# A change to a kernel

A Trainium2 kernel in raw Bass. Each change is traced through the code before it is run; then its result is given, and at the end why.

## The inputs

From the reference program:

~~~python
D_MODEL = 1024
BATCH = 1
SEQ = 1024
DEPTH = 2
DEC_BATCH = 1
DEC_SEQ = 32
PAST_LEN = 128
CHUNK = 64
N_META = 16
HEAD_DIM = 64
N_HEADS = 8
N_KV_HEADS = 2
N_GROUPS = N_HEADS // N_KV_HEADS
IDX_HEADS = 4
IDX_DIM = 64
ROT_DIM = HEAD_DIM // 4
ROPE_THETA = 500000.0
CONV_DIM = D_MODEL // 2
CONV_WIDTH = 3
D_FF = 4 * D_MODEL
TOPK_MAX = 256
Q_BLOCK = 128
EPS = 1e-6
Q_COLS = N_HEADS * HEAD_DIM
KV_COLS = N_KV_HEADS * HEAD_DIM
END_Q = Q_COLS
END_K = END_Q + KV_COLS
END_V = END_K + KV_COLS
END_IQ = END_V + IDX_HEADS * IDX_DIM
END_IK = END_IQ + IDX_DIM
END_IW = END_IK + IDX_HEADS
END_CB = END_IW + CONV_DIM
END_CC = END_CB + CONV_DIM
END_CX = END_CC + CONV_DIM
END_GA = END_CX + D_MODEL
D_IN = END_GA + D_MODEL
kernel_name = "hybrid_dsa_shortconv_stream_step"
_drawn_inputs = setup_inputs
def setup_inputs(seed: int = 0) -> dict:
    key = jax.random.key(seed)
    ks = jax.random.split(key, 16)
    f32 = jnp.float32
    def nrm(k, shape, scale):
        return jax.random.normal(k, shape, f32) * scale
    return {
        "x_prompt": nrm(ks[0], (BATCH, SEQ, D_MODEL), 1.0),
        "x_sample": nrm(ks[1], (DEC_BATCH, DEC_SEQ, D_MODEL), 1.0),
        "cache_k": nrm(ks[2], (DEPTH, DEC_BATCH, PAST_LEN, N_KV_HEADS, HEAD_DIM), 1.0),
        "cache_v": nrm(ks[3], (DEPTH, DEC_BATCH, PAST_LEN, N_KV_HEADS, HEAD_DIM), 1.0),
        "cache_kidx": nrm(ks[4], (DEPTH, DEC_BATCH, PAST_LEN, IDX_DIM), 1.0),
        "state_conv": nrm(ks[5], (DEPTH, DEC_BATCH, CONV_WIDTH - 1, CONV_DIM), 1.0),
        "meta_tokens": nrm(ks[6], (N_META, D_MODEL), 1.0),
        "norm_gains": 1.0 + nrm(ks[7], (DEPTH, 4, D_MODEL), 0.05),
        "w_in": nrm(ks[8], (DEPTH, D_MODEL, D_IN), D_MODEL ** -0.5),
        "conv_w": nrm(ks[9], (DEPTH, CONV_WIDTH, CONV_DIM), CONV_WIDTH ** -0.5),
        "w_attn_out": nrm(ks[10], (DEPTH, Q_COLS, D_MODEL), Q_COLS ** -0.5),
        "w_conv_out": nrm(ks[11], (DEPTH, CONV_DIM, D_MODEL), CONV_DIM ** -0.5),
        "w_o": nrm(ks[12], (DEPTH, D_MODEL, D_MODEL), D_MODEL ** -0.5),
        "w_up": nrm(ks[13], (DEPTH, D_MODEL, D_FF), D_MODEL ** -0.5),
        "w_down": nrm(ks[14], (DEPTH, D_FF, D_MODEL), D_FF ** -0.5),
    }
def setup_inputs(seed=0):
    import zlib
    import numpy as np
    out = dict(_drawn_inputs(seed))
    spreads = {}
    factors = {}
    for name, (base, spread) in spreads.items():
        noise = np.random.default_rng([zlib.crc32(name.encode()), seed]).standard_normal(out[name].shape)
        drawn = base * np.exp(spread * noise) if base else spread * noise
        out[name] = __import__('jax').numpy.asarray(drawn.astype(out[name].dtype))
    for name, factor in factors.items():
        out[name] = (out[name] * factor).astype(out[name].dtype)
    return out
~~~

## The kernel

This version passes the check below. Parts that the changes do not touch are left out, as marked.

~~~python
import numpy as np
import concourse.bass as bass
from concourse import mybir
from contextlib import ExitStack
F32, F32R, U32, BF16 = mybir.dt.float32, mybir.dt.float32r, mybir.dt.uint32, mybir.dt.bfloat16
I32 = mybir.dt.int32
ALU, ACT, AX = mybir.AluOpType, mybir.ActivationFunctionType, mybir.AxisListType
P = 128
D_MODEL, SEQ, DEPTH, DEC_SEQ, PAST = 1024, 1024, 2, 32, 128
CHUNK, N_META, HD, NH, NKV, NIDX, ROT = 64, 16, 64, 8, 2, 4, 16
CONV, D_FF, TOPK_P, TOPK_S, EPS = 512, 4096, 256, 40, 1e-6
GROUP = NH // NKV
KT = D_MODEL // P
META0, NEW0 = SEQ, SEQ + N_META
NTOK = SEQ + N_META + DEC_SEQ
T, NCH = 1074, 3
CW = T // NCH
PAST0, NKEY = NTOK, NTOK + PAST
SPECIAL = SEQ // P
MS = N_META + DEC_SEQ
ORDER = [SPECIAL] + list(range(SPECIAL))
ROWS = [P] * SPECIAL + [MS]
C_IK, C_K, C_V, C_IW = 768, 832, 960, 1088
QC, QG = 1092, 364
# ... lines 25 to 33 left out
EXT = [N_META + P * (i + 1) for i in range(SPECIAL)] + [MS + PAST]
RANKED = [SPECIAL] + list(range(1, SPECIAL))
SC_OFF, MB_OFF = {}, {}
_o = 0
for _t in RANKED:
    SC_OFF[_t] = _o
    _o += EXT[_t]
SC_COLS = _o
_o = 0
for _t in ORDER:
    MB_OFF[_t] = _o
    _o += EXT[_t]
MB_COLS = _o
BIG = 1e30
BITS = 31
def pieces(t):
    if t == SPECIAL:
        return [(0, META0, EXT[t])]
    out, c = [(0, META0, N_META)], N_META
    while c < EXT[t]:
        n = min(512 - c % 512, EXT[t] - c)
# ... lines 55 to 57 left out
def key_tiles(t):
    if t == SPECIAL:
        return [(0, META0, MS, SPECIAL), (MS, PAST0, PAST, SPECIAL + 1)]
    return [(N_META + P * j, P * j, P, j) for j in range(t + 1)] + [(0, META0, N_META, SPECIAL)]
def row_pieces(t):
    return pieces(t) if EXT[t] <= 1024 else [(0, 0, 512), (512, 512, 512)]
NGRP = 9 * NKV
ROW_UNITS = [(i, g) for i in range(NGRP) for g in range(0 if EXT[ORDER[i // NKV]] <= 1024 else -1, GROUP)]
ROW_NO = {u: k for k, u in enumerate(ROW_UNITS)}
NROW = len(ROW_UNITS)
LONG = max(EXT)
CONST_COLS = {"gain": DEPTH * 4 * KT, "convw": DEPTH * 3 * 4, "state": DEPTH * 4 * 2,
              "rcos": 9 * ROT, "rsin": 9 * ROT, "negk": 8, "posk": 8, "adm": EXT[SPECIAL], "ident": P}
def build(nc, d):
    ctx = ExitStack()
    with ctx:
        names = set()
        def sem(name):
            assert name not in names
            names.add(name)
            return ctx.enter_context(nc.semaphore(name))
# ... lines 79 to 84 left out
        def region(nbytes):
            o = top[0]
            top[0] = (o + nbytes + 31) // 32 * 32
            assert top[0] <= nc.sbuf_usable_end, top[0]
            return o
        def at(name, shape, dt, offset):
            return nc.alloc_sbuf_tensor_at(name, shape, dt, offset=offset)
# ... lines 92 to 94 left out
        r_x = region(KT * T * 4 + 160)
        r_a = region(2 * KT * QC * 4)
        r_h = region(2 * KT * T * 4)
        r_q = region(10 * 256 * 4 + 2 * NKEY * 4)
        r_w = region(4 * 1024 * 4)
        X = at("X", [P, KT, T], F32, r_x)
        SC = at("SC", [P, SC_COLS], F32, r_x)
        MB = at("MB", [P, MB_COLS], BF16, r_x + SC_COLS * 4)
        SB = at("SB", [P, QC], F32, r_x + SC_COLS * 4 + MB_COLS * 2 + 32)
        assert SC_COLS * 4 + MB_COLS * 2 + 32 + QC * 4 <= KT * T * 4 + 160
        GA = at("GA", [P, 2, T], F32, r_x)
        GB = at("GB", [P, 2, T], F32, r_x + 2 * ROW)
        MA = at("MA", [P, T], F32, r_x + 4 * ROW)
        MBB = at("MBB", [P, T], F32, r_x + 5 * ROW)
        MM = at("MM", [P, 2, T], F32, r_x + 6 * ROW)
        WQ = at("WQ", [P, 2, KT, QC], F32R, r_a)
        A = at("A", [P, 2, KT, T], F32R, r_a)
        CU = at("CU", [P, 1080], F32, r_a)
        CY = at("CY", [P, T], F32, r_a + 1080 * 4)
        CB = at("CB", [P, T], F32, r_a + 1080 * 4 + ROW)
        CC = at("CC", [P, T], F32, r_a + KT * T * 4)
        GS = at("GS", [P, 2, T], F32, r_a + KT * T * 4 + ROW)
        H = at("H", [P, 2, KT, T], F32R, r_h)
        HN = at("HN", [P, KT, T], F32, r_h + KT * T * 4)
        KS = at("KS", [P, 4, NKEY], F32R, r_h)
# ... lines 120 to 131 stand in the diff
        RS = at("RS", [P, T], F32, r_q + 3 * ROW)
        W = at("W", [P, 2, 2, KT, P], F32R, r_w)
        ST = at("ST", [P, NBLK, P], F32R, r_w)
        R0 = at("R0", [P, EXT[7]], F32, r_w + NBLK * P * 4)
        KH = at("KH", [P, 4, P], F32R, r_w + NBLK * P * 4 + 4160)
        assert NBLK * P * 4 + 4160 + 2048 <= 16384 and EXT[7] * 4 <= 4160
        r_m = r_x + SC_COLS * 4
        R1 = at("R1", [P, EXT[7]], F32, r_m)
        QH = at("QH", [P, NH, P], F32R, r_m + 4160)
        PR = at("PR", [P, 3, PAST], F32, r_m + 4160 + 4096)
# ... lines 142 to 148 stand in the diff
        RAW = own("RAW", [P, 2, QC], F32)
        IQ = own("IQ", [P, 4, P], F32R)
        RT = own("RT", [P, 2, NROT, ROT], F32)
        WI = own("WI", [P, 2, NIDX], F32)
        CST = own("CST", [P, sum(CONST_COLS.values())], F32)
        cst, _c = {}, 0
        for k, n in CONST_COLS.items():
            cst[k] = CST[:, _c:_c + n]
            _c += n
        SQRT = own("SQRT", [P, 1], F32)
        identr = own("identr", [P, P], F32R)
        ones = own("ones", [P, P], F32)
        MEAN = own("MEAN", [P, 3, 9], F32)
# ... lines 162 to 166 left out
        LEAST = own("LEAST", [P, 3 * GROUP], F32)
        TAIL = own("TAIL", [P, GROUP], F32)
        DEN = own("DEN", [P, 3 * GROUP], F32)
        RDEN = own("RDEN", [P, 3 * GROUP], F32)
        CO = own("CO", [P, 4, 4], F32)
        PS = ctx.enter_context(nc.psum_tensor("PS", [P, 8, 512], F32))
        def bank(b, n=3):
            return PS[:, b:b + n, 0:CW]
        def ch(ap):
            return ap.rearrange("p (c n) -> p c n", c=NCH)
        flat = PS[:, :, :].rearrange("p b n -> p (b n)")
# ... lines 178 to 184 left out
        slab_done = sem("slab_done")
        x_stored = sem("x_stored")
        xt_in = [sem("xt_in0"), sem("xt_in1")]
        sq_made, sq_added = sem("sq_made"), sem("sq_added")
        sums_done, std_done, rs_done, rs_bcast, rs_copied, norm_used = (
            sem("sums_done"), sem("std_done"), sem("rs_done"), sem("rs_bcast"), sem("rs_copied"),
            sem("norm_used"))
        h_hi, h_lo = sem("h_hi"), sem("h_lo")
        h2_lo = sem("h2_lo")
        x_new = sem("x_new")
        past_in, past_hi, past_lo = sem("past_in"), sem("past_hi"), sem("past_lo")
        past_stored = sem("past_stored")
        proj_done, sb_copied, roped, st_hi, st_lo = (
# ... lines 198 to 204 stand in the diff
        topk_step = sem("topk_step")
        gates_drained, gates_stored = sem("gates_drained"), [sem("gates_stored0"), sem("gates_stored1")]
# ... lines 207 to 213 stand in the diff
        o_made, o_hi, o_lo = sem("o_made"), sem("o_hi"), sem("o_lo")
        pads_zero, mask0 = sem("pads_zero"), sem("mask0")
        rs_step = sem("rs_step")
        gate_in = [sem("gate_in0"), sem("gate_in1")]
        half_done = sem("half_done")
        half_drained, merge_step, merge_drained, m_hi, m_lo = (
            sem("half_drained"), sem("merge_step"), sem("merge_drained"), sem("m_hi"), sem("m_lo"))
        wo_drained = sem("wo_drained")
        up_scaled = sem("up_scaled")
        up_drained, up_sq, a_hi, a_lo = sem("up_drained"), sem("up_sq"), sem("a_hi"), sem("a_lo")
        acc_zero, down_drained = sem("acc_zero"), sem("down_drained")
        y_out = sem("y_out")
        N_TOPK = 8 + 11 + 11 * BITS + 1 + 8 * 7 + 1
        STEPS = [(a, kv, kt) for a in range(9) for kv in range(NKV) for kt in range(len(key_tiles(ORDER[a])))]
        NU = len(STEPS)
        ENDS = [u + 1 for u, (_, _, kt) in enumerate(STEPS) if u + 1 == NU or STEPS[u + 1][2] == 0]
        block = ctx.enter_context(nc.Block())
        @block.sync
        def _(sp):
            sp.dma_start(CST[:, :], d["consts"]).then_inc(inputs_in, 16)
            for l in range(DEPTH):
                for k in range(KT):
                    sp.wait_ge(raw_split, l * NRAW + k + 1)
                    sp.dma_start(RAW[:, k % 2, :], d["w_qkv"][bass.ds(l * KT + k, 1), :, :]
                                 .rearrange("a p c -> p (a c)")).then_inc(raw_in[k % 2], 16)
                with sp.Fori(0, NSLAB // 2) as g:
                    for s in range(2):
                        sp.wait_ge(raw_split, l * NRAW + KT + g * 2 + s + 1)
                        sp.dma_start(RAW[:, s, 0:KT * P],
                                     d["w_slab"][bass.ds(l * NSLAB + g * 2 + s, 1), :, :]
# ... lines 244 to 254 left out
        def _(g_):
# ... lines 256 to 301 left out
        def _(pe):
# ... lines 303 to 307 left out
            def slab_step(s, b0, act, k, first, last):
                for w, a in ((0, 0), (0, 1), (1, 0)):
                    for c in range(NCH):
                        mm = nc.tensor.matmul(PS[:, b0 + c, 0:CW], W[:, s, w, k, :],
# ... lines 312 to 324 left out
            def sums(n):
                pe.wait_ge(sq_added, (n + 1) * KT)
                for t in range(9):
                    m = ROWS[t] if t < 8 else T - SEQ
                    last = nc.tensor.matmul(PS[0:m, 6, t:t + 1], SS[:, t * P:t * P + m], ones[:, 0:1],
                                            start=True, stop=True)
                last.then_inc(sums_done, 1)
            def broadcast(n, b0=0):
                for t in range(9):
                    pe.wait_ge(rs_done, n * 9 + t + 1)
                    m = ROWS[t] if t < 8 else T - SEQ
# ... lines 336 to 344 left out
            for l in range(DEPTH):
                norm(l * 4)
                pe.wait_ge(rs_copied, (l * 4 + 1) * 2)
                def proj(n, ks=range(KT)):
                    if n >= 9:
                        return
                    t = ORDER[n]
                    m = ROWS[t]
                    if n and 0 in ks:
                        pe.wait_ge(sb_copied, l * 9 + n)
                    for k in ks:
# ... lines 356 to 359 left out
                        for a, w in ((0, 0), (0, 1), (1, 0)):
                            for b in range(3):
                                last = nc.tensor.matmul(PS[0:m, b, 0:QG], H[:, a, k, t * P:t * P + m],
# ... lines 363 to 367 left out
                def turn(n, blocks, b0, evacs):
                    m = ROWS[ORDER[n]]
                    if evacs:
                        pe.wait_ge(turned_out, l * 36 + evacs)
                    for i, blk in enumerate(blocks):
# ... lines 373 to 376 left out
                def scores(n, h):
                    t = ORDER[n]
                    m = ROWS[t]
                    if t not in RANKED:
                        return
                    j = RANKED.index(t)
# ... lines 383 to 425 left out
                            pe.wait_ge(idx_relu, (l + 1) * 32)
                        else:
                            jj, ww = divmod(i - 2, 3)
                            if ww == 0:
                                pe.wait_ge(cc_drained, l * 4 + jj + 1)
                            else:
                                pe.wait_ge(conv_drained, l * 8 + 2 * jj + ww)
                        slab(l, i, i % 2, 3 * (i % 2), H)
                with pe.Fori(0, NGATE // 2) as g:
                    for s in range(2):
                        slab_in(l, S_GATE + g * 2 + s)
                        pe.wait_ge(conv_drained, l * 8 + 7 + s)
                        pe.wait_ge(gates_drained, l * NGATE + g * 2 + s + 1)
# ... lines 439 to 455 stand in the diff
                        if q < 0:
                            pe.wait_ge(tail_masked, (l * NKV + before % NKV + 1) * GROUP)
                        else:
                            pe.wait_ge(masked, (l * NGRP + before) * GROUP + q + 1)
                    c0 = 1024 * (k % 2)
                    if g < 0:
                        units = [(q, N_META * q, META0, N_META) for q in range(GROUP)]
                    else:
                        units = [(g, dst, key, w) for dst, key, w in row_pieces(t)]
                    for q, dst, key, w in units:
                        for x in range(2):
                            last = nc.tensor.matmul(flat[0:m, c0 + dst:c0 + dst + w],
                                                    QS[:, a % 3, GROUP * kv + q, 0:m],
                                                    KS[:, 2 * kv + x, key:key + w],
                                                    start=(x == 0), stop=(x == 1))
                    last.then_inc(logit_done, 1)
                def turn_p(u):
                    a, kv, kt = STEPS[u]
                    t, i = ORDER[a], NKV * a + kv
                    m = ROWS[t]
                    dst, _, w, _ = key_tiles(t)[kt]
                    if u >= 2:
                        pe.wait_ge(pt_made, l * NU + u - 1)
                    for g in range(GROUP):
                        if kt == 0:
                            pe.wait_ge(p_ready, (l * NGRP + i) * GROUP + g + 1)
                        last = nc.tensor.transpose(PS[0:w, 4 + u % 2, g * m:(g + 1) * m],
                                                   prob(i, g)[0:m, dst:dst + w], cst["ident"][0:m, 0:m])
                    last.then_inc(turned_p, 1)
                def values(u):
                    a, kv, kt = STEPS[u]
                    t = ORDER[a]
                    m = ROWS[t]
                    _, _, w, vt = key_tiles(t)[kt]
# ... lines 490 to 496 stand in the diff
                for i, g in ROW_UNITS:
                    if i < 2:
                        logits(i, g)
                turn_p(0)
                for u, (a, kv, kt) in enumerate(STEPS):
                    i, n = NKV * a + kv, len(key_tiles(ORDER[a]))
                    for j, g in ROW_UNITS:
                        if j == i + 2 and min(max(g, 0), n - 1) == kt:
                            logits(j, g)
                    if u + 1 < NU:
                        turn_p(u + 1)
                    values(u)
                with pe.Fori(0, NMERGE // 2) as g:
                    for s in range(2):
                        pe.wait_ge(conv_lo, (l + 1) * 4)
                        pe.wait_ge(masked, (l + 1) * NGRP * GROUP)
# ... lines 513 to 580 left out
        def _(act):
            def copy(out, in_):
                return nc.scalar.activation(out, in_, ACT.Copy)
# ... lines 584 to 587 left out
            def std(n, b0=0):
                nc.scalar.activation(SQRT[:, :], cst["ident"][:, 0:1], ACT.Sqrt).then_inc(act_self, 1)
                act.wait_ge(sums_done, n + 1)
                nc.scalar.activation(MEAN[:, 0, 0:8], PS[:, 6, 0:8], ACT.Copy,
                                     scale=1.0 / D_MODEL, bias=EPS).then_inc(act_self, 1)
                nc.scalar.activation(MEAN[0:T - SEQ, 0, 8:9], PS[0:T - SEQ, 6, 8:9], ACT.Copy,
# ... lines 594 to 597 left out
                copy(RS[:, 0:SEQ], flat[:, b0 * 512:b0 * 512 + SEQ]).then_inc(rs_copied, 1)
                o = CW if b0 else SEQ
                copy(RS[:, SEQ:T], flat[:, o:o + T - SEQ]).then_inc(rs_copied, 1)
            def split_h(l):
                for j in range(KT):
                    act.wait_ge(norm_used, l * 3 * KT + j + 1)
                    copy(H[:, 0, j, :], HN[:, j, :]).then_inc(h_hi, 1)
# ... lines 605 to 614 left out
            act.wait_ge(inputs_in, 16)
            copy(identr[:], cst["ident"][:]).then_inc(consts_ready, 1)
            for s_ in (gates_drained, wo_drained, up_drained):
                act.sem_inc(s_, 2)
            for s_ in (gates_stored[0], gates_stored[1], conv_out):
                act.sem_inc(s_, 16)
            act.sem_inc(x_new, KT)
            for l in range(DEPTH):
                for j in range(KT):
                    act.wait_ge(x_in[j // 2], 16)
                    act.wait_ge(x_new, l * 2 * KT + j + 1)
                    square(l * 4, j)
                for j in range(KT):
# ... lines 628 to 634 stand in the diff
                act.dma_start(PR[:, :, :], d["past_k"][bass.ds(l, 1)].rearrange("a p x n -> p (a x) n"))\
                   .then_inc(past_in, 16)
                act.wait_ge(past_in, (l + 1) * 32)
                copy(IK[:, 0, PAST0:NKEY], PR[:, 0, :]).then_inc(past_hi, 1)
                copy(KH[:, 0:4:2, :], PR[:, 1:3, :]).then_inc(past_hi, 1)
                def relu_scores(n, h):
                    m, t = ROWS[ORDER[n]], ORDER[n]
                    if t not in RANKED:
                        return
                    j = RANKED.index(t)
                    act.wait_ge(idx_done, l * 32 + 4 * j + h + 1)
                    if 4 * j + h >= 2:
                        act.wait_ge(idx_added, l * 32 + 4 * j + h - 1)
                    dst = (R0, R1)[h % 2]
                    nc.scalar.activation(dst[0:m, 0:EXT[t]], flat[0:m, 2560:2560 + EXT[t]], ACT.Relu)\
                        .then_inc(idx_relu, 1)
                def copy_out(n):
                    if n >= 9:
                        return
                    m, nn = ROWS[ORDER[n]], l * 9 + n
                    act.wait_ge(proj_done, nn + 1)
                    if n:
                        act.wait_ge(st_lo, nn * 3)
                        act.wait_ge(wi_copied, nn)
                        act.wait_ge(cache_out, nn * 16)
                        act.wait_ge(v_put, nn)
                    copy(SB[0:m, :].rearrange("p (b c) -> p b c", b=3), PS[0:m, 0:3, 0:QG])\
                        .then_inc(sb_copied, 1)
                def put_v(n):
                    if n >= 9:
# ... lines 665 to 671 stand in the diff
                        return
                    t, m, nn = ORDER[n], ROWS[ORDER[n]], l * 9 + n
                    act.wait_ge(roped, nn + 1)
                    act.dma_start(d["kvi"][bass.ds(l, 1), t * P:t * P + m, :].rearrange("a m c -> (a m) c"),
                                  SB[0:m, C_IK:C_IW]).then_inc(cache_out, 16)
                    if n:
                        act.wait_ge(turned, l * 27 + 3 * n)
                    copy(ST[0:m, 0:12, 0:HD],
                         SB[0:m, 0:C_IK].rearrange("p (h c) -> p h c", c=HD)).then_inc(st_hi, 1)
                    for half in range(2):
                        copy(ST[0:m, 12:18:2, half * HD:(half + 1) * HD],
                             SB[0:m, C_IK:C_V].rearrange("p (h c) -> p h c", c=HD)).then_inc(st_hi, 1)
                copy_out(0)
                act.wait_ge(past_lo, (l + 1) * 2)
                act.dma_start(d["ks_keep"][:, :, PAST0:NKEY], KH[:, :, :].bitcast(F32)).then_inc(past_stored, 16)
                put_v(0)
                stage(0)
                for n, t in enumerate(ORDER):
                    m, nn = ROWS[t], l * 9 + n
# ... lines 691 to 697 left out
                    copy(IQ[:, :, 0:m], PS[:, 3, :].rearrange("p (h n) -> p h n", h=4)[:, :, 0:m])\
                        .then_inc(turned_out, 1)
                    copy(IK[:, :, t * P:t * P + m],
                         PS[:, 4, 0:2 * P].rearrange("p (h n) -> p h n", h=2)[:, :, 0:m])\
# ... lines 702 to 704 left out
                    copy(QH[:, :, 0:m], flat[:, 1536:2560].rearrange("p (h n) -> p h n", h=NH)[:, :, 0:m])\
# ... lines 706 to 712 left out
                    copy(KH[:, :, 0:m], PS[:, 3, :].rearrange("p (h n) -> p h n", h=4)[:, :, 0:m])\
# ... lines 714 to 719 left out
                def conv_hi_copy(j):
                    act.wait_ge(conv_drained, l * 8 + 2 * j + 2)
                    copy(A[:, 0, 4 + j, :], CB[:, :]).then_inc(conv_hi, 1)
                for j in range(4):
# ... lines 724 to 726 left out
                    copy(ch(CC[:, :]), bank(3 * (3 * j % 2))).then_inc(cc_drained, 1)
# ... lines 728 to 731 left out
                act.dma_start(d["conv_o"][bass.ds(l, 1)].rearrange("a p j c -> p (a j) c"), CO[:, :, :])\
                   .then_inc(conv_out, 16)
                with act.Fori(0, NGATE // 2) as g:
                    for s in range(2):
                        act.wait_ge(slab_done, l * NSLAB + S_GATE + g * 2 + s + 1)
                        act.wait_ge(gates_stored[s], (l * 8 + g + 1) * 16)
                        nc.scalar.activation(ch(GS[:, s, :]), bank(3 * s), ACT.Sigmoid)\
                            .then_inc(gates_drained, 1)
                        act.wait_ge(gates_drained, l * NGATE + g * 2 + s + 3)
                        act.dma_start(d["gates"][bass.ds(g * 2 + s, 1), :, :]
                                      .rearrange("a p c -> p (a c)"), GS[:, s, :])\
                            .then_inc(gates_stored[s], 16)
                act.wait_ge(slab_done, l * NSLAB + S_MERGE)
                act.wait_ge(ks_stored, (l + 1) * 9 * 16)
                act.wait_ge(qs_stored, (l + 1) * 9 * 16)
                def q_load(a):
# ... lines 748 to 757 stand in the diff
                    act.wait_ge(o_made, (l * 18 + i + 1) * 2)
                    copy(A[:, 0, 2 * kv:2 * kv + 2, t * P:t * P + m], O2[:, i % 2, :, 0:m]).then_inc(o_hi, 1)
                def exponent(i, g):
                    t, c = ORDER[i // NKV], i % 3 * GROUP + g
                    m, row = ROWS[t], prob(i, g)[0:ROWS[t], 0:EXT[t]]
                    act.wait_ge(masked, (l * NGRP + i) * GROUP + g + 1)
                    nc.scalar.activation(row, row, ACT.Exp, bias=LEAST[0:m, c:c + 1], scale=-1.0,
                                         accum_out=DEN[0:m, c:c + 1]).then_inc(exp_done, 1)
                for g in range(GROUP):
                    exponent(0, g)
                i = 0
                for u, (a, kv, kt) in enumerate(STEPS):
                    t, now = ORDER[a], NKV * a + kv
                    m, w, n = ROWS[t], key_tiles(t)[kt][2], len(key_tiles(t))
                    if kv == 0 and kt == 0 and 0 < a < 7:
                        q_load(a + 2)
# ... lines 774 to 776 left out
                    copy(PT[0:w, u % 3, 0:GROUP * m], PS[0:w, 4 + u % 2, 0:GROUP * m]).then_inc(pt_made, 1)
                    for g in range(GROUP):
# ... lines 779 to 786 left out
                def gate_load(i, s):
                    for buf, i0 in ((GA, 0), (GB, 8)):
                        act.dma_start(buf[:, s, :], d["gates"][bass.ds(i0 + i, 1), :, :]
                                      .rearrange("a p c -> p (a c)")).then_inc(gate_in[s], 16)
                def merge_tile(g, s, more):
                    n = l * NMERGE + g * 2 + s
                    act.wait_ge(merge_step, n + 1)
                    copy(H[:, 0, bass.ds(g * 2 + s, 1), :].rearrange("p a n -> p (a n)"), MM[:, s, :])\
# ... lines 795 to 806 left out
                for s in range(2):
                    n = l * NMERGE + NMERGE - 2 + s
                    act.wait_ge(merge_step, n + 1)
                    copy(H[:, 0, NMERGE - 2 + s, :], MM[:, s, :]).then_inc(m_hi, 1)
                with act.Fori(0, NWO // 2) as g:
                    for s in range(2):
# ... lines 813 to 815 left out
                        copy(X[:, bass.ds(g * 2 + s, 1), :].rearrange("p a (c n) -> p (a c) n", c=NCH),
# ... lines 817 to 819 left out
                for j in range(KT):
                    act.wait_ge(x_new, (l * 2 + 1) * KT + j + 1)
                    nc.scalar.activation(H[:, 0, j, :], X[:, j, :], ACT.Copy,
                                         scale=cst["gain"][:, bass.ds(l * 32 + 16 + j, 1)]).then_inc(h_hi, 1)
# ... lines 824 to 826 left out
                with act.Fori(0, NFB) as b:
                    with act.Fori(0, 4) as g:
                        for s in range(2):
# ... lines 830 to 835 left out
                            copy(A[:, 0, bass.ds(g * 2 + s, 1), :].rearrange("p a n -> p (a n)"),
# ... lines 837 to 846 left out
        def _(dve):
# ... lines 848 to 858 left out
            def inv_rms(n):
# ... lines 860 to 869 left out
                for t in range(9):
                    m = ROWS[t] if t < 8 else T - SEQ
                    V_.tensor_scalar(DN[0:m, t, 0:m], cst["ident"][0:m, 0:m], MEAN[0:m, 2, t:t + 1], 2.0,
                                     ALU.mult, ALU.mult).then_inc(rs_done, 1)
            def scale_row(l, w, j):
                V_.scalar_tensor_tensor(X[:, j, :] if w % 2 else HN[:, j, :], X[:, j, :], cst["gain"][:, bass.ds(l * 32 + w * 8 + j, 1)],
# ... lines 876 to 886 left out
            def lo_row(l, j):
                dve.wait_ge(x_new, (l * 2 + 1) * KT + j + 1)
                dve.wait_ge(h_hi, (l * 2 + 1) * KT + j + 1)
                V_.scalar_tensor_tensor(H[:, 1, j, :], X[:, j, :], cst["gain"][:, bass.ds(l * 32 + 16 + j, 1)],
# ... lines 891 to 898 left out
                    V_.tensor_tensor(X[:, j, :], X[:, j, :], XT[:, j, :], ALU.add).then_inc(x_new, 1)
                    if w == 0 and j:
                        lo_row(l, j - 1)
                if w == 0:
                    lo_row(l, KT - 1)
            V_.memset(MEAN[:, :, :], 1.0)
            V_.memset(CNT[:], 0.0).then_inc(consts_ready, 1)
            for s_ in (a_lo, down_drained):
                dve.sem_inc(s_, 2)
            for s_ in (merge_drained, half_drained):
                dve.sem_inc(s_, 1)
            dve.wait_ge(inputs_in, 16)
            for l in range(DEPTH):
# ... lines 912 to 918 stand in the diff
                                 ALU.subtract).then_inc(past_lo, 1)
                V_.tensor_tensor(KH[:, 1:4:2, :], PR[:, 1:3, :], KH[:, 0:4:2, :].bitcast(F32),
                                 ALU.subtract).then_inc(past_lo, 1)
                def rotate(n):
                    if n >= 9:
                        return
                    t, m, nn = ORDER[n], ROWS[ORDER[n]], l * 9 + n
                    heads = SB[0:m, 0:NROT * HD].rearrange("p (h c) -> p h c", c=HD)
                    cos = cst["rcos"][0:m, t * ROT:(t + 1) * ROT].unsqueeze(1).broadcast_to([m, NROT, ROT])
                    sin = cst["rsin"][0:m, t * ROT:(t + 1) * ROT].unsqueeze(1).broadcast_to([m, NROT, ROT])
                    hr = ROT // 2
                    dve.wait_ge(sb_copied, nn + 1)
                    V_.tensor_tensor(RT[0:m, 0, :, :], heads[:, :, 0:ROT], cos, ALU.mult).then_inc(rope_step, 1)
                    V_.tensor_tensor(RT[0:m, 1, :, 0:hr], heads[:, :, hr:ROT], sin[:, :, 0:hr],
# ... lines 933 to 937 left out
                    V_.tensor_copy(WI[0:m, n % 2, :], SB[0:m, C_IW:QC]).then_inc(wi_copied, 1)
# ... lines 939 to 941 left out
                def lo_parts(n):
                    if n >= 9:
                        return
                    m, nn = ROWS[ORDER[n]], l * 9 + n
                    dve.wait_ge(roped, nn + 1)
                    dve.wait_ge(st_hi, (nn + 1) * 3)
                    V_.tensor_tensor(ST[0:m, 0:12, HD:P], SB[0:m, 0:C_IK].rearrange("p (h c) -> p h c", c=HD),
                                     ST[0:m, 0:12, 0:HD].bitcast(F32), ALU.subtract).then_inc(st_lo, 1)
                    for half in range(2):
                        V_.tensor_tensor(ST[0:m, 13:18:2, half * HD:(half + 1) * HD],
                                         SB[0:m, C_IK:C_V].rearrange("p (h c) -> p h c", c=HD),
                                         ST[0:m, 12:18:2, 0:HD].bitcast(F32), ALU.subtract).then_inc(st_lo, 1)
                def add_scores(n, h):
                    t, m = ORDER[n], ROWS[ORDER[n]]
                    if t not in RANKED:
                        return
                    j = RANKED.index(t)
                    row = SC[0:m, SC_OFF[t]:SC_OFF[t] + EXT[t]]
# ... lines 960 to 962 left out
                    src = (R0, R1)[h % 2][0:m, 0:EXT[t]]
# ... lines 964 to 980 left out
                def by_segment(pick, b0):
                    for c, nb, lo, hi, col in segs:
                        n = nb * (hi - lo)
                        o, x = (ap.rearrange("p (c n) -> p c n", c=nb) for ap in pick(c * CW + lo, col, n))
                        last = V_.tensor_tensor(o, PS[:, b0 + c:b0 + c + nb, lo:hi], x, ALU.mult)
                    return last
                def conv_input(j):
                    st = cst["state"][:, bass.ds(l * 8 + j * 2, 2)]
                    cw = [cst["convw"][:, bass.ds(l * 12 + w * 4 + j, 1)] for w in range(3)]
# ... lines 990 to 1019 left out
                k_ = [0]
                def did(ins):
                    ins.then_inc(topk_step, 1)
                    k_[0] += 1
                def settled():
                    dve.wait_ge(topk_step, l * N_TOPK + k_[0])
                def row(t):
                    return SC[0:ROWS[t], SC_OFF[t]:SC_OFF[t] + EXT[t]]
                dve.wait_ge(idx_added, (l + 1) * 32)
                did(V_.tensor_tensor(row(SPECIAL), row(SPECIAL), cst["adm"][0:MS, :], ALU.add))
                for t in RANKED[1:]:
                    did(V_.memset(SC[0:CHUNK, SC_OFF[t] + EXT[t] - CHUNK:SC_OFF[t] + EXT[t]], -BIG))
                settled()
                def count(c, t, at_least, op):
                    m = ROWS[t]
                    did(V_.tensor_scalar(PASS[0:m, SC_OFF[t]:SC_OFF[t] + EXT[t]], row(t), at_least, cst["negk"][0:m, c:c + 1],
                                         op, ALU.add, accum_out=CNT[0:m, c:c + 1]))
                for c, t in enumerate(RANKED):
# ... lines 1038 to 1046 left out
                for b in range(BITS - 1, -1, -1):
                    did(V_.scalar_tensor_tensor(TC[:], TU[:], 1 << b, TX[:], ALU.bitwise_or, ALU.bitwise_xor))
                    settled()
                    for c, t in enumerate(RANKED):
                        count(c, t, TC[0:ROWS[t], c:c + 1].bitcast(F32), ALU.is_ge)
                    settled()
                    did(V_.tensor_scalar(TC[:], CNT[:], 0.0, float(1 << b), ALU.is_ge, ALU.mult))
                    settled()
                    did(V_.tensor_tensor(TU[:], TU[:], TC[:], ALU.bitwise_or))
                    j, step = divmod(BITS - 1 - b - 1, 3)
                    if b < BITS - 1 and step == 0 and 1 <= j <= 4:
                        conv_lo_part(j - 1)
                    if b < BITS - 1 and step < 2 and j < 4:
                        (conv_input, conv_gate)[step](j)
                    settled()
                did(V_.tensor_tensor(TC[:], TU[:], TX[:], ALU.bitwise_xor))
                settled()
                dve.wait_ge(cache_out, (l + 1) * 9 * 16)
                dve.wait_ge(qs_stored, (l + 1) * 9 * 16)
# ... lines 1066 to 1079 stand in the diff
                                                  ALU.add, ALU.max))
                        settled()
                        did(V_.tensor_tensor_scan(rank[:, 0:MS], eq[:, 0:MS], eq[:, 0:MS], rank[:, e - 1:e],
                                                  ALU.add, ALU.max))
# ... lines 1084 to 1096 stand in the diff
                def mask_row(i, g):
                    a = i // NKV
                    t, k = ORDER[a], ROW_NO[i, g]
                    m, c0, c = ROWS[t], 1024 * (k % 2), i % 3 * GROUP + g
                    dve.wait_ge(logit_done, l * NROW + k + 1)
                    if i >= 3:
                        dve.wait_ge(turned_p, l * NU + ENDS[i - 3])
                    if g < 0:
                        for q in range(GROUP):
                            last = V_.tensor_tensor_reduce(
                                prob(i, q)[0:m, 0:N_META], flat[0:m, c0 + N_META * q:c0 + N_META * (q + 1)],
                                MB[0:m, MB_OFF[t]:MB_OFF[t] + N_META], -HD ** -0.5, 3e38, ALU.add, ALU.min,
                                TAIL[0:m, q:q + 1])
                            last.then_inc(tail_masked, 1)
                        return
                    first, w = row_pieces(t)[0][1], sum(w for _, _, w in row_pieces(t))
                    lo, start = EXT[t] - w, 3e38
                    if lo:
                        dve.wait_ge(tail_masked, (l * NKV + i % NKV) * GROUP + g + 1)
                        start = TAIL[0:m, g:g + 1]
                    V_.tensor_tensor_reduce(prob(i, g)[0:m, lo:lo + w], flat[0:m, c0:c0 + w],
                                            MB[0:m, MB_OFF[t] + lo:MB_OFF[t] + lo + w], -HD ** -0.5, start,
                                            ALU.add, ALU.min, LEAST[0:m, c:c + 1]).then_inc(masked, 1)
                def normalise(i, g):
                    t, c, n = ORDER[i // NKV], i % 3 * GROUP + g, (l * NGRP + i) * GROUP + g + 1
                    m, row_ = ROWS[t], prob(i, g)[0:ROWS[t], 0:EXT[t]]
# ... lines 1123 to 1126 left out
                def outputs(i):
                    a, kv = divmod(i, NKV)
                    m = ROWS[ORDER[a]]
# ... lines 1130 to 1132 left out
                    for odd in range(2):
                        o = PS[0:HD, 6 + kv, 0:GROUP * m].rearrange("p (g o m) -> p g o m", o=2, m=m)
                        V_.tensor_copy(O2[odd * HD:(odd + 1) * HD, i % 2, :, 0:m], o[:, :, odd, :])\
                            .then_inc(o_made, 1)
                def o_lo_part(i):
                    a, kv = divmod(i, NKV)
                    t, m = ORDER[a], ROWS[ORDER[a]]
                    dve.wait_ge(o_hi, l * 18 + i + 1)
                    V_.tensor_tensor(A[:, 1, 2 * kv:2 * kv + 2, t * P:t * P + m], O2[:, i % 2, :, 0:m],
                                     A[:, 0, 2 * kv:2 * kv + 2, t * P:t * P + m].bitcast(F32),
                                     ALU.subtract).then_inc(o_lo, 1)
                for i, g in ROW_UNITS:
                    if i < 2:
                        mask_row(i, g)
                for g in range(GROUP):
                    normalise(0, g)
                for i in range(NGRP + 1):
                    for g in range(-1, GROUP):
                        if (i + 2, g) in ROW_NO:
# ... lines 1152 to 1162 stand in the diff
                        dve.wait_ge(half_done, n + 1)
                        dve.wait_ge(gate_in[s], (l * 4 + g + 1) * 32)
                        V_.tensor_tensor(ch(MBB[:, :]), bank(3), ch(GB[:, s, :]), ALU.mult)\
                            .then_inc(merge_drained, 1)
                        dve.wait_ge(slab_done, l * NSLAB + S_MERGE + g * 2 + s + 1)
                        V_.tensor_tensor(ch(MA[:, :]), bank(0), ch(GA[:, s, :]), ALU.mult)\
                            .then_inc(half_drained, 1)
                        dve.wait_ge(merge_drained, n + 2)
                        dve.wait_ge(half_drained, n + 2)
                        V_.tensor_tensor(MM[:, s, :], MA[:, :], MBB[:, :], ALU.add).then_inc(merge_step, 1)
                        dve.wait_ge(merge_step, n + 1)
                        dve.wait_ge(m_hi, n + 1)
                        V_.tensor_tensor(H[:, 1, bass.ds(g * 2 + s, 1), :].rearrange("p a n -> p (a n)"),
                                         MM[:, s, :],
                                         H[:, 0, bass.ds(g * 2 + s, 1), :].bitcast(F32)
# ... lines 1178 to 1187 left out
                def up(b):
                    with dve.Fori(0, 4) as g:
                        for s in range(2):
                            i = l * 32 + b * 8 + g * 2 + s
                            jj = bass.ds(g * 2 + s, 1)
# ... lines 1193 to 1202 left out
                def down(b, j, s):
                    row_ = X[:, bass.ds(j, 1), :].rearrange("p a (c n) -> p (a c) n", c=NCH)
# ... lines 1205 to 1222 left out
def _consts():
# ... lines 1224 to 1229 left out
    for t in range(9):
        m = ROWS[t]
# ... lines 1232 to 1236 left out
    adm = np.full((P, EXT[SPECIAL]), -BIG, np.float32)
# ... lines 1238 to 1241 left out
def _arrays(x_prompt, x_sample, cache_k, cache_v, cache_kidx, state_conv, meta_tokens,
# ... lines 1243 to 1245 left out
    x[0:SEQ], x[META0:NEW0], x[NEW0:NTOK] = x_prompt[0], meta_tokens, x_sample[0]
    a = {"xT": x.reshape(T, KT, P).transpose(2, 1, 0)}
    ends = np.cumsum([NH * HD, NKV * HD, NKV * HD, NIDX * HD, HD, NIDX, CONV, CONV, CONV, D_MODEL])
# ... lines 1249 to 1263 left out
    a["past_v"] = cache_v[:, 0]
# ... lines 1265 to 1270 left out
OUTS = {"yT": (P, KT, T), "kvi": (DEPTH, NTOK, C_IW - C_IK), "conv_o": (DEPTH, P, 4, 4)}
def program(nc, arrays):
# ... lines 1273 to 1277 left out
    d["ks_keep"] = nc.dram_tensor("ks_keep", (P, 4, NKEY), F32, kind="Internal").ap()
    d["gates"] = nc.dram_tensor("gates", (NGATE, P, T), F32, kind="Internal").ap()
    build(nc, d)
def kernel(**inputs):
# ... lines 1282 to 1289 left out
    def stream(c0, c1, heads):
        z = kvi[:, :, c0:c1].reshape((DEPTH, NTOK) + heads)
        return (np.concatenate([z[:, META0:NEW0], z[:, 0:SEQ]], 1)[:, None], z[:, None, NEW0:NTOK])
    ki, k, v = stream(0, 64, (HD,)), stream(64, 192, (NKV, HD)), stream(192, 320, (NKV, HD))
    conv = [co[..., 2 * i:2 * i + 2].transpose(0, 3, 2, 1).reshape(DEPTH, 1, 2, CONV) for i in range(2)]
    return (y[None, 0:SEQ], y[None, NEW0:NTOK], k[0], v[0], ki[0], conv[0], k[1], v[1], ki[1], conv[1])
~~~

## The check

Each version is built for the chip and then run in the instruction-level simulator with its race detector on. The run must end, and the outputs must be finite and agree with the reference within bounds. A version can fail by a data race, a semaphore race, a deadlock, NaN or inf, wrong values, a read of memory that it has not written, or a refusal by the build. The simulator fills memory that was never written with NaN and refuses most reads of bytes that still belong to an earlier tile.

## Change 1, to the kernel above

~~~diff
--- before.py
+++ after.py
@@ -120,12 +120,13 @@
         r_k = r_h + 16 * NKEY
         QS = at("QS", [P, 3, NH, P], F32R, r_k)
         PA = at("PA", [P, 2 * GROUP, LONG], F32, r_k + 12288)
-        PB = at("PB", [P, GROUP, LONG], F32, r_x)
+        PB = at("PB", [P, GROUP * LONG], F32, r_x)
         O2 = at("O2", [P, 2, 2, P], F32, r_k + 12288 + 2 * GROUP * LONG * 4)
         assert 16 * NKEY + 12288 + 2 * GROUP * LONG * 4 + 2048 <= 2 * KT * T * 4 and GROUP * LONG <= SC_COLS
         def prob(i, g):
-            return PA[:, i % 3 * GROUP + g, :] if i % 3 < 2 else PB[:, g, :]
-        V = at("V", [P, 10, NKV, P], F32, r_q)
+            e = EXT[ORDER[i // NKV]]
+            return PA[:, i % 3 * GROUP + g, :] if i % 3 < 2 else PB[:, g * e:(g + 1) * e]
+        V = at("V", [P, 10, NKV, HD], F32, r_q)
         IK = at("IK", [P, 2, NKEY], F32R, r_q + 10 * 256 * 4)
         SQ = at("SQ", [P, 2, T], F32, r_q)
         SS = at("SS", [P, T], F32, r_q + 2 * ROW)
@@ -142,7 +143,8 @@
         assert 4160 + 4096 + 3 * PAST * 4 <= MB_COLS * 2
         PASS = at("PASS", [P, SC_COLS], BF16, r_q + 10 * 256 * 4)
         assert SC_COLS * 2 <= 2 * NKEY * 4
-        RANK = at("RANK", [P, EXT[7]], F32, r_q + 10 * 256 * 4)
+        RANK = at("RANK", [P, EXT[7]], F32, r_q + 10 * NKV * HD * 4)
+        assert 10 * NKV * HD + EXT[7] <= 10 * 256
         PT = at("PT", [P, 3, 512], F32, r_q + 10 * 256 * 4)
         XT = at("XT", [P, KT, T], F32, r_h)
         DN = at("DN", [P, 9, P], F32, r_a + 2 * KT * QC * 4 - 9 * P * 4)
@@ -198,7 +200,7 @@
             sem("proj_done"), sem("sb_copied"), sem("roped"), sem("st_hi"), sem("st_lo"))
         rope_step, wi_copied = sem("rope_step"), sem("wi_copied")
         cache_out = sem("cache_out")
-        v_put, v_ones = sem("v_put"), sem("v_ones")
+        v_put = sem("v_put")
         turned, turned_out = sem("turned"), sem("turned_out")
         qs_stored, ks_stored = sem("qs_stored"), sem("ks_stored")
         idx_done, idx_relu, idx_added = sem("idx_done"), sem("idx_relu"), sem("idx_added")
@@ -207,7 +209,7 @@
         cc_drained, conv_drained, conv_step = sem("cc_drained"), sem("conv_drained"), sem("conv_step")
         conv_hi, conv_lo, conv_out = sem("conv_hi"), sem("conv_lo"), sem("conv_out")
         conv_tap = sem("conv_tap")
-        qs_in, ks_in = [sem("qs_in0"), sem("qs_in1"), sem("qs_in2")], [sem("ks_in0"), sem("ks_in1")]
+        qs_in, ks_in = [sem("qs_in0"), sem("qs_in1"), sem("qs_in2")], [sem("ks_in0"), sem("ks_in1"), sem("ks_in2")]
         logit_done, masked, tail_masked = sem("logit_done"), sem("masked"), sem("tail_masked")
         exp_done, rden_made, p_ready = sem("exp_done"), sem("rden_made"), sem("p_ready")
         turned_p, pt_made, pv_done = sem("turned_p"), sem("pt_made"), sem("pv_done")
@@ -439,17 +441,14 @@
                         slab(l, g, s, 3 * s, H)
                 pe.wait_ge(gates_drained, (l + 1) * NGATE + 2)
                 pe.wait_ge(v_put, (l + 1) * 9)
-                pe.wait_ge(v_ones, l + 1)
                 pe.wait_ge(past_in, (l + 1) * 32)
-                pe.wait_ge(mask0, (l + 1) * 2)
-                pe.wait_ge(topk_step, (l + 1) * N_TOPK)
                 def logits(i, g):
                     a, kv = divmod(i, NKV)
                     t = ORDER[a]
                     m, k = ROWS[t], ROW_NO[i, g]
                     if kv == 0 and (i, g - 1) not in ROW_NO:
-                        if a < 2:
-                            pe.wait_ge(ks_in[a], (l + 1) * 16)
+                        if a in (0, 1, 3):
+                            pe.wait_ge(ks_in[(a + 1) // 2], (l + 1) * 16)
                         pe.wait_ge(qs_in[a % 3], (l * 3 + a // 3 + 1) * 16)
                     if k >= 2:
                         before, q = ROW_UNITS[k - 2]
@@ -490,7 +489,7 @@
                     pe.wait_ge(pt_made, l * NU + u + 1)
                     if kt == 0 and a > 0:
                         pe.wait_ge(o_made, (l * NGRP + NKV * (a - 1) + kv + 1) * 2)
-                    nc.tensor.matmul(PS[:, 6 + kv, 0:GROUP * m], V[0:w, vt, kv, :],
+                    nc.tensor.matmul(PS[0:HD, 6 + kv, 0:GROUP * m], V[0:w, vt, kv, :],
                                             PT[0:w, u % 3, 0:GROUP * m],
                                      start=(kt == 0), stop=(kt == len(key_tiles(t)) - 1))\
                         .then_inc(pv_done, 1)
@@ -628,7 +627,7 @@
                     keep(j)
                 std(l * 4)
                 act.wait_ge(rs_bcast, l * 4 + 1)
-                act.dma_start(V[:, 9, :, 0:HD], d["past_v"][bass.ds(l, 1)].rearrange("a p x n -> p (a x) n"))\
+                act.dma_start(V[:, 9, :, :], d["past_v"][bass.ds(l, 1)].rearrange("a p x n -> p (a x) n"))\
                    .then_inc(past_in, 16)
                 split_h(l)
                 act.wait_ge(x_stored, (l * 2 + 1) * KT * 16)
@@ -665,7 +664,7 @@
                         return
                     t, m, nn = ORDER[n], ROWS[ORDER[n]], l * 9 + n
                     act.wait_ge(sb_copied, nn + 1)
-                    copy(V[0:m, t, :, 0:HD], SB[0:m, C_V:C_IW].rearrange("p (v c) -> p v c", v=NKV))\
+                    copy(V[0:m, t, :, :], SB[0:m, C_V:C_IW].rearrange("p (v c) -> p v c", v=NKV))\
                         .then_inc(v_put, 1)
                 def stage(n):
                     if n >= 9:
@@ -748,10 +747,9 @@
                     m = ROWS[ORDER[a]]
                     act.dma_start(QS[:, a % 3, :, 0:m].bitcast(F32), d["qs_keep"][ORDER[a], :, :, 0:m])\
                         .then_inc(qs_in[a % 3], 16)
-                for i, cols in enumerate((slice(META0, NKEY), slice(0, META0))):
+                for i, cols in enumerate((slice(META0, NKEY), slice(0, 2 * P), slice(2 * P, META0))):
                     act.dma_start(KS[:, :, cols].bitcast(F32), d["ks_keep"][:, :, cols]).then_inc(ks_in[i], 16)
                     q_load(i)
-                q_load(2)
                 def o_hi_copy(i):
                     a, kv = divmod(i, NKV)
                     t, m = ORDER[a], ROWS[ORDER[a]]
@@ -912,7 +910,6 @@
                 add_square(l * 4, KT - 1)
                 inv_rms(l * 4)
                 dve.wait_ge(rs_bcast, l * 4 + 1)
-                V_.memset(V[:, :, :, HD:P], 1.0).then_inc(v_ones, 1)
                 normed_split(l, 0, l * 2)
                 dve.wait_ge(past_hi, (l + 1) * 2)
                 V_.tensor_tensor(IK[:, 1, PAST0:NKEY], PR[:, 0, :], IK[:, 0, PAST0:NKEY].bitcast(F32),
@@ -1066,14 +1063,18 @@
                 V_.memset(MB[:, MB_OFF[0]:MB_OFF[0] + EXT[0]], 0.0).then_inc(mask0, 1)
                 dve.wait_ge(mask0, l * 2 + 1)
                 V_.memset(MB[0:CHUNK, MB_OFF[0] + N_META + CHUNK:MB_OFF[0] + EXT[0]], -BIG).then_inc(mask0, 1)
-                for c, t in enumerate(RANKED):
-                    m, e = ROWS[t], EXT[t]
-                    mask, eq, rank = MB[0:m, MB_OFF[t]:MB_OFF[t] + e], SB[0:m, 0:e], RANK[0:m, 0:e]
+                def mask_views(t):
+                    m, e, c = ROWS[t], EXT[t], RANKED.index(t)
+                    return m, e, c, MB[0:m, MB_OFF[t]:MB_OFF[t] + e], SB[0:m, 0:e], RANK[0:m, 0:e]
+                def mask_count(t):
+                    m, e, c, mask, eq, _ = mask_views(t)
                     kth = TC[0:m, c:c + 1].bitcast(F32)
                     did(V_.tensor_scalar(mask, row(t), kth, cst["negk"][0:m, c:c + 1], ALU.is_gt, ALU.add,
                                          accum_out=CNT[0:m, c:c + 1]))
                     did(V_.tensor_scalar(eq, row(t), kth, None, ALU.is_equal))
                     settled()
+                def mask_rank(t):
+                    m, e, c, _, eq, rank = mask_views(t)
                     did(V_.tensor_scalar(NEED[0:m, c:c + 1], CNT[0:m, c:c + 1], -1.0, None, ALU.mult))
                     if t == SPECIAL:
                         did(V_.tensor_tensor_scan(rank[:, MS:e], eq[:, MS:e], eq[:, MS:e], 0.0,
@@ -1084,13 +1085,21 @@
                     else:
                         did(V_.tensor_tensor_scan(rank, eq, eq, 0.0, ALU.add, ALU.max))
                     settled()
+                def mask_keep(t):
+                    m, e, c, mask, eq, rank = mask_views(t)
                     did(V_.scalar_tensor_tensor(eq, rank, NEED[0:m, c:c + 1], eq, ALU.is_le, ALU.mult))
                     settled()
                     did(V_.scalar_tensor_tensor(mask, mask, 1.0, eq, ALU.subtract, ALU.add))
                     settled()
+                def mask_big(t):
+                    mask = mask_views(t)[3]
                     did(V_.tensor_scalar(mask, mask, BIG, None, ALU.mult))
                     settled()
-                assert k_[0] == N_TOPK, (k_[0], N_TOPK)
+                for t in RANKED[:-2]:
+                    mask_count(t)
+                    mask_rank(t)
+                    mask_keep(t)
+                    mask_big(t)
                 dve.wait_ge(gates_stored[0], (l + 1) * 8 * 16 + 16)
                 dve.wait_ge(gates_stored[1], (l + 1) * 8 * 16 + 16)
                 V_.memset(A[:, :, 0:4, NTOK:T].bitcast(F32), 0.0).then_inc(pads_zero, 1)
@@ -1152,11 +1161,14 @@
                             mask_row(i + 2, g)
                         if g == 0 and i:
                             outputs(i - 1)
+                        if g == 1 and 6 <= i < 14:
+                            (mask_count, mask_rank, mask_keep, mask_big)[(i - 6) % 4](RANKED[-2 + (i - 6) // 4])
                         if g == 2 and i > 1:
                             o_lo_part(i - 2)
                         if g >= 0 and i + 1 < NGRP:
                             normalise(i + 1, g)
                 o_lo_part(9 * NKV - 1)
+                assert k_[0] == N_TOPK, (k_[0], N_TOPK)
                 with dve.Fori(0, NMERGE // 2) as g:
                     for s in range(2):
                         n = l * NMERGE + g * 2 + s
~~~

### Trace

1. The diff in order.
 - `PB` becomes flat, and `prob` packs its rows by extent `e`. `V` shrinks from 128 to 64 columns per head.
 - `RANK` moves to `r_q + 5120`, with an assert.
 - `v_ones` goes and a third `ks_in` semaphore comes.
 - PE drops its waits on `v_ones`, `mask0` and `topk_step`. `logits` waits on `ks_in` at a = 0, 1, 3.
 - `values` writes `PS[0:HD, 6 + kv]`.
 - The `past_v` DMA and `put_v` use full `V` rows.
 - The `KS` load is in three slices, with `q_load` 0..2 in the loop.
 - The ones memset goes.
 - Mask building is split into four functions. Tiles 6 and 7 are built inside the attention loop, and the count assert moves after it.

2. Space in `r_q`. `V` takes 10*2*64*4 = 5120 bytes. `RANK` takes 1040*4 = 4160, so 5120..9280, below `PT`/`PASS`/`IK` at 10240. The assert gives 1280 + 1040 = 2320 <= 2560. `RANK` therefore no longer shares bytes with `PT`, which ACT writes while the late masks run, nor with `V`, which PE reads.

3. Does `V[:, 9]`, now at 4608..5120, collide with `SQ` (0..8592)? The DMA is issued after `act.wait_ge(rs_bcast, l * 4 + 1)`. The broadcast follows `rs_done`, which follows the sums, and `sums` waits `sq_added >= (n + 1) * KT`. Every square has been consumed by then. `SS` starts at 8640 and is no longer touched. Closed by that chain. The shape `p (a x) n` is [128, 2, 64] on both sides.

4. Do the missing ones matter? `outputs` reads `PS[0:HD, 6 + kv, ...]`, and the denominators come from `accum_out=DEN`, with `normalise` before `p_ready`. `V[0:w, vt, kv, :]` has 64 columns, matching the 64 output partitions. Rows 64..127 of banks 6 and 7 have no printed reader in the attention. Lines 1130 to 1132 are left out; the printed copies need only the lower half. All 64 columns of each tile are written by `put_v` or the DMA, awaited through `v_put` and `past_in`.

5. Extents: tiles 0..7 are 144, 272, 400, 528, 656, 784, 912, 1040; tile 8 is 176. `SC_OFF`: 8 at 0, 1 at 176, 2 at 448, 3 at 848, 4 at 1376, 5 at 2032, 6 at 2816, 7 at 3728, total 4768. Can `PB`, at the same base, overwrite the scores of tiles 6 and 7 before `mask_count` reads them? Only units with i % 3 == 2 write it:
 - i = 2 (tile 0): 576 columns.
 - i = 5 (tile 1): 1088.
 - i = 8 (tile 3): 2112, written at loop trip 6, perhaps before `mask_count(6)`, which reads 2816..3728. Disjoint.
 - i = 11 (tile 4): 2624, written at trip 9. `mask_count(7)` at trip 10 reads 3728..4768. Disjoint.
 - i = 14 (tile 6): 3648, written at trip 12, after both counts.
 - i = 17: 4160, at trip 15.
The old stride of 1040 would have reached the rows; the packed stride does not. ACT's in-place exponentials stay inside the same ranges.

6. Packing puts row g of unit i over other rows of unit i-3. Is it enough to await the old row? `mask_row` waits `turned_p >= l * NU + ENDS[i - 3]`, which is the whole of unit i-3 with all four heads, before its first write, g = -1 included. Closed. The largest use is 4*1040 = 4160 columns, exactly `PB`. Both branches of `prob` yield a two-dimensional view, so the row slices hold.

7. Timing of the late masks. Trips 6, 7, 8, 9 run count, rank, keep, big on `RANKED[-2]` = 6; trips 10..13 do tile 7. Tile 6 is a = 7, i = 14, first masked at trip 12. Tile 7 is a = 8, i = 16, first masked at trip 14. Both masks are ready and settled. `SB` holds `eq` between trips; no printed attention line writes `SB`, and its bytes, from 28928 of `r_x`, lie above `PB`. `CNT` from trip 6 is read at trip 7 and no other count intervenes. The allocation of `TC`, `CNT` and `NEED` is in left-out lines.

8. Counts: per tile 2 + 2 + 2 + 1 = 7 increments, plus one more for the SPECIAL scan, giving 8*7 + 1 as `N_TOPK` expects. The assert now follows trip 13, so it holds, and layer 1 starts from base `N_TOPK`. `settled()` waits for DVE's own earlier increments only, so it cannot form a cycle with PE or ACT.

9. PE lost its `mask0` wait. That formerly ordered the second memset before DVE's read of `MB` for tile 0, through `logit_done`. The per-op DRAIN does not make a Vector read after a Vector write safe, and a semaphore does, as the Trainium skill's "VectorE: DVE Perf Modes" states. After that memset come `mask_count(8)` and its `settled()`, and many more for tiles 1..5. PSUM's page calls VectorE's queue strict FIFO and says engine-attached updates fire on completion. Does a later instruction's increment cover the memset? The kernel itself relies on this: `V_.memset(MEAN...)` has no increment and is covered by the next memset's `consts_ready`, and `by_segment` hands back only its last instruction. Tile 0's mask is ordered before `mask_row(2, 0)`.

10. PE lost its `topk_step` wait, so units k = 0 and 1 may fill banks 0..3 during the radix loop. Who else reads those banks then? The gate slabs waited `conv_drained >= l * 8 + 8`, so DVE's `conv_input` and `conv_gate` PSUM reads are over; the `cc_drained` waits came with the slabs; `gates_drained >= (l + 1) * NGATE + 2` ends ACT's reads. From k = 2 on, `logits` waits for `masked` or `tail_masked`, which DVE issues after the early masks. `turn_p` waits `p_ready`, so `PT`'s overwrite of `PASS` also follows the bit loop. No bank conflict is left.

11. `KS` slices: 1024..NKEY, 0..256, 256..1024. a = 0 needs the first. a = 1 and a = 2 need keys up to 128 and 256, covered by the second plus the metas. a = 3 needs 384 and waits `ks_in[2]`; (a + 1)//2 gives 0, 1, 2. Each semaphore carries one DMA per layer, awaited at (l + 1)*16, so no other DMA can fill the count. `QS` slots 0, 1, 2 load as formerly.

12. Post-attention reuse: merges and the next norm's `SQ` come after `masked >= (l + 1) * NGRP * GROUP`, which lies beyond trip 13, so `RANK` is dead. A left-out wait on the full `topk_step` total on ACT or PE before attention would hang, but no printed line has one.

13. Weighing: the riskiest new access is `mask_count(7)` reading `SC` from column 3728 at trip 10 while `PB` rows live below. The packed stride (2624 columns by then) closes it. The dropped `mask0` wait is covered by the Vector `settled()` calls. A pass is the forecast; the residue is in the left-out lines.

Verdict before the run: it passes the check (chance of passing: 87 in 100).

### Result

The version passed the check. It also gave the right result on a Trainium2 chip.

## Why change 1 passed

A near version read memory that it had not written, or went out of bounds:

~~~text
RuntimeError: Attempt to read data for sbuf tensor SC_50 (id: 7) accessed memory that's potentially conflicting with
  - PB_70 (line 91, 
~~~

From that version to this one:

~~~diff
--- before.py
+++ after.py
@@ -121,9 +121,10 @@
         QS = at("QS", [P, 3, NH, P], F32R, r_k)
         PA = at("PA", [P, 2 * GROUP, LONG], F32, r_k + 12288)
-        PB = at("PB", [P, GROUP, LONG], F32, r_x)
+        PB = at("PB", [P, GROUP * LONG], F32, r_x)
         O2 = at("O2", [P, 2, 2, P], F32, r_k + 12288 + 2 * GROUP * LONG * 4)
         assert 16 * NKEY + 12288 + 2 * GROUP * LONG * 4 + 2048 <= 2 * KT * T * 4 and GROUP * LONG <= SC_COLS
         def prob(i, g):
-            return PA[:, i % 3 * GROUP + g, :] if i % 3 < 2 else PB[:, g, :]
+            e = EXT[ORDER[i // NKV]]
+            return PA[:, i % 3 * GROUP + g, :] if i % 3 < 2 else PB[:, g * e:(g + 1) * e]
         V = at("V", [P, 10, NKV, HD], F32, r_q)
         IK = at("IK", [P, 2, NKEY], F32R, r_q + 10 * 256 * 4)
~~~

The riskiest place is the late building of the masks for tiles 6 and 7. `PB` and `SC` both start at `r_x`, and `mask_count` still reads scores at trips 6 and 10, after units with i % 3 == 2 have written `PB`. The score rows lie at columns 2816..3728 (tile 6) and 3728..4768 (tile 7). The line that keeps them whole is `PB[:, g * e:(g + 1) * e]`. Units 2, 5, 8 and 11 reach only columns 576, 1088, 2112 and 2624. Unit 14 reaches 3648 at trip 12, after both counts.

The near version used `PB[:, g, :]`, a stride of 1040. Row g = 3 then starts at 3120: unit 2 writes 3120..3264 at trip 0 and unit 5 writes 3120..3392 at trip 3, both inside tile 6's scores. Unit 11 would write 3120..3776, into tile 7's. The message names a read of `SC` over bytes that now belong to `PB`. It does not name the instruction; the first such read is likely `mask_count(6)` at trip 6. The layout rule comes from the code, and the refusal from the message.

Packing also lays rows over other heads' old rows. The wait on `ENDS[i - 3]` covers the whole old unit.

The trace in hindsight. The forecast was right. Step 5 decided it, with the packed extents against the offsets of `SC`; step 6 closed the reuse that packing adds. Step 10 is false in "units k = 0 and 1 may fill banks 0..3": both belong to the tile with extent 176, so they write columns 0..176 and 1024..1200, in banks 0 and 2 only. Its conclusion stands. Step 4 (`outputs`), step 7 (`TC`, `CNT`, `NEED`) and step 12 (waits on `topk_step`) left doubts on lines left out. The pass in the simulator shows no fault there that it detects, and step 12's hang did not occur. The right result on the chip is one run's outcome; it does not prove the ordering in step 9, which rests on later Vector increments.

To carry over. When work is moved later into a loop whose buffer shares bytes with that work's input, list per trip the columns each unit writes, stride included, against the columns still to be read. If rows are packed by a varying extent, check that the reuse wait covers every row of the old unit.
